# A change to a kernel

A Trainium2 kernel in raw Bass. Each change is traced through the code before it is run; then its result is given, and at the end why.

## The inputs

From the reference program:

~~~python
D_MODEL = 1024
BATCH = 1
SEQ = 512
DEPTH = 2
DEC_BATCH = 8
DEC_SEQ = 1
PAST_LEN = 1024
PAGE_SIZE = 128
N_MIXERS = 2
N_NSA_LAYERS = (DEPTH + 1) // 2
N_SSM_LAYERS = DEPTH // 2
N_HEADS = 16
HEAD_DIM = 64
N_KV_HEADS = 4
GROUP = N_HEADS // N_KV_HEADS
CMP_BLOCK = 32
CMP_STRIDE = 16
CMP_RATIO = CMP_BLOCK // CMP_STRIDE
SEL_BLOCK = 64
TOP_N = 16
WINDOW = 512
Q_CHUNK = 64
ROPE_THETA = 10000.0
Q_W = N_HEADS * HEAD_DIM
KV_W = N_KV_HEADS * HEAD_DIM
IN_W = Q_W + 6 * KV_W + 3 * N_HEADS
SSM_GROUP = 16
SSM_GROUPS = D_MODEL // SSM_GROUP
SSM_STATE = 64
D_FF = 4 * D_MODEL
EPS = 1e-6
NEG = -1e30
FORCE = 1e9
kernel_name = 'nsa_s5_hybrid_decoder_step'
~~~

The reference program's inputs, by name, type and shape:

~~~text
x_prompt: float32 [1, 512, 1024]
x_sample: float32 [8, 1, 1024]
cache_kv_cmp: float32 [1, 80, 128, 2, 4, 64]
cache_kv_sel: float32 [1, 80, 128, 2, 4, 64]
cache_kv_win: float32 [1, 8, 512, 2, 4, 64]
state_ssm: float32 [1, 8, 2, 64, 64]
page_table: int32 [8, 8]
norm_g: float32 [2, 4, 1024]
mlp_w1: float32 [2, 1024, 4096]
mlp_w2: float32 [2, 4096, 1024]
nsa_w_in: float32 [1, 1024, 2608]
nsa_w_o: float32 [1, 1024, 1024]
nsa_cmp_w1: float32 [1, 2, 2048, 64]
nsa_cmp_w2: float32 [1, 2, 64, 64]
nsa_cmp_pe: float32 [1, 2, 32, 64]
s5_a_re: float32 [1, 64, 64]
s5_a_im: float32 [1, 64, 64]
s5_log_dt: float32 [1, 64]
s5_b_re: float32 [1, 64, 64, 16]
s5_b_im: float32 [1, 64, 64, 16]
s5_c_re: float32 [1, 64, 16, 64]
s5_c_im: float32 [1, 64, 16, 64]
s5_d: float32 [1, 1024]
s5_w_glu: float32 [1, 1024, 1024]
s5_b_glu: float32 [1, 1024]
~~~

## The kernel

This version passes the check below. Parts that the changes do not touch are left out, as marked.

~~~python
from contextlib import ExitStack, contextmanager
import numpy as np
import concourse.bass as bass
from concourse import mybir
F32 = mybir.dt.float32
I32 = mybir.dt.int32
ACT = mybir.ActivationFunctionType
ALU = mybir.AluOpType
AX = mybir.AxisListType
P = 128
D = 1024
SEQ = 512
NB = 8
T = SEQ + NB
HALF = T // 2
KD = D // P
QT = SEQ // P
DFF = 4 * D
KF = DFF // P
NH, HD, NKV, GRP = 16, 64, 4, 4
KVW = NKV * HD
ROW = 2 * KVW
PAST, PAGE = 1024, 128
NPAGE = PAST // PAGE
POOL_PAGES = (5 * NB * NPAGE + 3) // 4
WIN = 512
STRIDE = 16
NSUB = PAST // STRIDE
NCS = NSUB - 1
NSUBP = SEQ // STRIDE
NCP = NSUBP - 1
SELB = 64
NSEL = PAST // SELB + 1
# ... lines 34 to 36 left out
G, CH, NS = 64, 16, 64
GP = G // 2
L = 8
NCH = SEQ // L
# ... lines 41 to 65 left out
    c0, s0 = np.arange(NCS) * STRIDE, np.arange(NSEL) * SELB
# ... lines 67 to 76 left out
    def __init__(self, nc, ctx, dram):
        self.nc, self.ctx, self.dram, self.sems = nc, ctx, dram, []
        self.psum = ctx.enter_context(nc.psum_tensor("psum", [P, 8, 512], F32))
    def buf(self, name, shape, dt=F32, ctx=None):
        return (ctx or self.ctx).enter_context(self.nc.sbuf_tensor(name, shape, dt))
    def sem(self, name):
        self.sems.append(self.nc.alloc_semaphore(name=name))
        return self.sems[-1]
    @contextmanager
    def part(self):
        self.sems = []
        yield
        self.nc.clear_and_free_semaphores(self.sems)
        self.nc.all_engine_barrier()
def rows_of(t):
    return P if t < QT else NB
def stage_inputs(c):
    nc, ps = c.nc, c.psum
    tables, loaded, x_in = c.sem("tables_loaded"), c.sem("const_loaded"), [c.sem(f"x_in{t}") for t in range(QT + 1)]
    turned, kept = c.sem("x_turned"), c.sem("x_kept")
# ... lines 97 to 159 left out
def rms_parts(c, name, src, sq, rs, src_ready=lambda eng: None):
    nc, ps = c.nc, c.psum
    squared, added, summed, rooted, ready = (c.sem(f"{name}_{x}") for x in ("squared", "added", "summed", "rooted", "ready"))
    rs = rs[:]
    def act_part(act):
# ... lines 165 to 172 left out
    def pe_part(pe):
        pe.wait_ge(added, KD - 1)
        for h in range(2):
            mm = nc.tensor.matmul(ps[:, h, 0:HALF], c.ones[:], sq[:, 3, h * HALF:(h + 1) * HALF], start=True, stop=True)
        mm.then_inc(summed, 1)
    def dve_part(dve):
        src_ready(dve)
        for k in range(1, KD):
            dve.wait_ge(squared, k + 1)
            if k >= 2:
                dve.wait_ge(added, k - 1)
            nc.vector.tensor_add(sq[:, 3, :], sq[:, 3, :], sq[:, (k - 1) % 3, :]).then_inc(added, 1)
        dve.wait_ge(summed, 1)
        dve.wait_ge(rooted, 2)
        nc.vector.reciprocal(rs, rs).then_inc(ready, 1)
        dve.wait_ge(ready, 1)
    return act_part, pe_part, dve_part
def norm_parts(c, name, src, dst, layer, which, sq, rs):
    nc = c.nc
    act_part, pe_part, rms_dve = rms_parts(c, name, src, sq, rs)
    done = c.sem(f"{name}_done")
    def dve_part(dve):
        rms_dve(dve)
        for k in range(KD):
            col = (layer * 4 + which) * KD + k
# ... lines 198 to 395 stand in the diff
    nblk = 5
    landed = [c.sem(f"proj_w_landed{s}") for s in range(2)]
    gate_landed, table_landed = c.sem("proj_gate_w_landed"), c.sem("proj_table_landed")
    block_read, filled, freed = c.sem("proj_block_read"), c.sem("proj_bank_filled"), c.sem("proj_bank_freed")
    q_kept, swapped, swap_freed, roped = (c.sem(f"proj_{x}") for x in ("q_kept", "q_swapped", "swap_freed", "q_roped"))
    t1_sem, link, gated, written = c.sem("proj_t1"), c.sem("proj_link"), c.sem("proj_gate_exp"), c.sem("proj_written")
    with ExitStack() as mine:
        w = c.buf("proj_w", [P, 2, KD, NG], ctx=mine)
        wg = c.buf("proj_gate_w", [P, KD, 3 * NH], ctx=mine)
        tmp = c.buf("proj_tmp", [P, T], ctx=mine)
# ... lines 406 to 409 left out
        with nc.Block() as block:
            @block.sync
            def _(sp):
                for b, name in ((swap, "c_swap"), (rope_t, "c_ropeT"), (rope, "c_rope")):
                    sp.dma_start(b[:], c.dram[name]).then_inc(table_landed, 16)
                for j in range(nblk):
                    if j >= 2:
                        sp.wait_ge(block_read, j - 1)
                    sp.dma_start(w[:, j % 2], w_in[:, :, bass.ts(j, NG)]).then_inc(landed[j % 2], 16)
                sp.dma_start(wg[:], w_in[:, :, nblk * NG:]).then_inc(gate_landed, 16)
                compress_first_loads(c, sp)
                names = ("kv_cmp", "kv_sel", "kv_win")
                for b in range(3):
                    for t in range(QT + 1):
                        sp.wait_ge(roped, 8 + b * (QT + 1) + t + 1)
                        if t < QT:
                            dst = c.dram[f"{names[b]}_prompt"][0, 0, t * P:(t + 1) * P].rearrange("t s h d -> t (s h d)")
                        elif b < 2:
                            dst = c.dram[f"{names[b]}_sample"][0, :, 0].rearrange("t s h d -> t (s h d)")
                        else:
                            dst = c.dram["kv_win_sample"][0, :, WIN - 1].rearrange("t s h d -> t (s h d)")
# ... lines 431 to 435 left out
                def start_bank(k):
                    if k == 0 and step >= 6:
                        pe.wait_ge(freed, step - 5)
# ... lines 439 to 580 left out
    nc, ps = c.nc, c.psum
    units, quads = NB // 2 + 1, 4
    steps = 2 * units
    w_ready, landed, pe_turned = c.cmp_w_ready, c.cmp_landed, c.sem("cmp_pe_turned")
    raw, w1, w2, pe_rows = c.cmp_raw, c.cmp_w1, c.cmp_w2, c.cmp_pe_rows
    turned, kept, summed = c.sem("cmp_turned"), [c.sem("cmp_kept_dve"), c.sem("cmp_kept_act")], c.sem("cmp_summed")
    quad_read = c.sem("cmp_quad_read")
    shifted, added, gelued = c.sem("cmp_shifted"), c.sem("cmp_added"), c.sem("cmp_gelued")
# ... lines 589 to 594 left out
        bias = c.buf("cmp_bias", [P, 2], ctx=mine)
        tmp = c.buf("cmp_tmp", [HD, 2, 512], ctx=mine)
# ... lines 597 to 615 left out
            def _(pool):
                queries_pool(pool)
            @block.sync
            def _(sp):
                for g in range(2, NB * NPAGE // 4):
                    if g >= RQ:
                        sp.wait_ge(quad_read, g - RQ + 1)
                    load_quad(c, sp, g)
# ... lines 624 to 773 left out
    nc, ps = c.nc, c.psum
    turned, kept = c.sem("att_k_turned"), c.sem("att_k_kept")
# ... lines 776 to 780 left out
            def _(pe):
                for n in range(4):
                    kind, a = divmod(n, 2)
                    for t in range(QT):
                        mm = nc.tensor.transpose(ps[:, n, t * P:(t + 1) * P], c.kv[:, t, 1 + kind, a * P:(a + 1) * P], c.ident[:])
                    mm.then_inc(turned, 1)
            @block.vector
            def _(dve):
                for n in range(4):
                    kind, a = divmod(n, 2)
                    dve.wait_ge(turned, n + 1)
                    for to in range(2):
                        nc.vector.tensor_copy(kT[to * HD:(to + 1) * HD, kind, 2 * a, :], ps[0:HD, n, :]).then_inc(kept, 1)
            @block.scalar
            def _(act):
                for n in range(4):
                    kind, a = divmod(n, 2)
                    act.wait_ge(kept, 2 * (n + 1))
                    for to in range(2):
                        nc.scalar.copy(kT[to * HD:(to + 1) * HD, kind, 2 * a + 1, :], ps[HD:P, n, :])
        scored, masked, least_d, subbed, exped, scaled = (c.sem(f"attc_{x}") for x in ("scored", "masked", "least", "sub", "exp", "scaled"))
        turned_p, kept_p, summed, rec, gated, pmasked = (c.sem(f"attc_{x}") for x in ("turned", "kept", "summed", "rec", "gated", "pmasked"))
# ... lines 803 to 887 left out
        scored, lowered, exped, recip, scaled, turned_u, kept_u, unit_mul = (
            c.sem(f"att_{x}") for x in ("scored", "lowered", "exped", "recip", "scaled", "turned", "kept", "read"))
# ... lines 890 to 988 left out
    nc, ps = c.nc, c.psum
# ... lines 990 to 997 left out
        for which, src in enumerate((c.qT, c.qrT)):
# ... lines 999 to 1008 left out
        for which in range(2):
# ... lines 1010 to 1013 left out
    def dve_part(dve):
        dve.wait_ge(k_turned, 1)
        nc.vector.tensor_copy(c.knT[:], ps[:, 6, 0:4 * NB].rearrange("p (w a b) -> p w a b", w=2, a=2)).then_inc(k_kept, 1)
    return pool_part, pe_part, dve_part
def stage_sample_attention(c):
    nc, ps = c.nc, c.psum
# ... lines 1020 to 1023 left out
    landed = [[c.sem(f"sa_{kv}_landed{s}") for s in range(RS)] for kv in "kv"]
    written = [c.sem(f"sa_written{s}") for s in range(RS)]
    v_read = c.sem("sa_v_read")
    turned, kept, scored, s_done = c.sem("sa_turned"), c.sem("sa_kept"), c.sem("sa_scored"), c.sem("sa_scores_done")
# ... lines 1028 to 1082 left out
            def _(pool):
                for n in range(NB, 2 * NB):
                    load(pool, n)
# ... lines 1086 to 1097 left out
                def product(n):
                    b, r = divmod(n, 6)
                    part, a = divmod(r, 2)
                    pe.wait_ge(kept, n + 1)
                    nc.tensor.matmul(ps[:, part, :], c.qz[:, 1, a, b, :], kT[:, n % 4, :],
                                     start=(b == 0 and a == 0), stop=(b == NB - 1 and a == 1)).then_inc(scored, 1)
# ... lines 1104 to 1254 left out
        c.oT = c.xT
# ... lines 1256 to 1267 left out
COLS = NCH + 2 * NB
HCOLS = NCH + NB
DVE_GROUPS = 40
C_BANKS = (2, 3, 4, 7)
# ... lines 1272 to 1275 left out
    for _ in range(parts - 1):
# ... lines 1277 to 1281 left out
class Chain:
    def __init__(self, c, eng, name):
        self.eng, self.sem, self.n = eng, c.sem(name), 0
    def __call__(self, ins):
        self.n += 1
        ins.then_inc(self.sem, 1)
        self.eng.wait_ge(self.sem, self.n)
# ... lines 1289 to 1297 left out
def ssm_side(c, keep):
    nc, dram = c.nc, c.dram
# ... lines 1300 to 1303 left out
    c.ut = c.buf("ut", [P, G, COLS], ctx=keep)
    flat = c.ut[:].rearrange("p g x -> p (g x)")
    n_pw, n_bbx = 2 * (L + 1) * A_COLS, G * 2 * CH
    c.pw = flat[:, 0:n_pw].rearrange("p (i e x) -> p i e x", i=2, e=L + 1)
    c.bbx = flat[:, n_pw:n_pw + n_bbx].rearrange("p (g x) -> p g x", g=G)
# ... lines 1309 to 1320 stand in the diff
        def wide(x, n=G):
            return x.unsqueeze(2).to_broadcast([P, n, CH])
        def act_part(act):
            log_dt = dram["s5_log_dt"]
            act.dma_start(dt[:, 0:G], log_dt.to_broadcast([P, G])).then_inc(dt_loaded, 16)
            for i, name in enumerate(("s5_b_re", "s5_b_im")):
                bb = dram[name][0].rearrange("g n c -> n g c")
                act.dma_start(bx[i * NS:(i + 1) * NS], bb).then_inc(b_loaded, 16)
                act.dma_start(by[(1 - i) * NS:(2 - i) * NS], bb).then_inc(b_loaded, 16)
            act.wait_ge(dt_loaded, 16)
            for w in range(2):
                half = slice(w * NS, (w + 1) * NS)
                nc.scalar.activation(dt[half, G:], dt[half, 0:G].rearrange("p (q w) -> p w q", w=2)[:, w], ACT.Exp).then_inc(act_sem, 1)
            act.wait_ge(act_sem, 2)
            nc.scalar.activation(dt[:, 0:G], dt[:, 0:G], ACT.Exp).then_inc(act_sem, 1)
# ... lines 1336 to 1339 left out
        def dve_part(dve):
# ... lines 1341 to 1345 left out
            for shift, out in ((0.0, s2), (0.25, s3)):
# ... lines 1347 to 1349 left out
                src = z[:, 1]
                for part in split(TWO_PI, 3):
                    link(ve.scalar_tensor_tensor(out[:], s1[:], -part, src, ALU.mult, ALU.add))
                    src = out[:]
# ... lines 1354 to 1445 left out
    nc, ps = c.nc, c.psum
    dram = c.dram
# ... lines 1448 to 1453 left out
        def buf(name, shape):
            return c.buf("st_" + name, shape, ctx=mine)
# ... lines 1456 to 1458 left out
        tmp = buf("tmp", [P, G, CH])
        xc = buf("xc", [P, L, KD, COLS])
        kz = buf("kz", [P, G // 4, (2 * L - 1) * CH])
        tmp_p = c.y[:, 5:7].rearrange("p k t -> p (k t)")[:, 0:G * CH].rearrange("p (g c) -> p g c", c=CH)
# ... lines 1463 to 1501 left out
            def _(pool):
                link = Chain(c, pool, "st_pool_link")
                nc.gpsimd.memset(xc[:, :, :, NCH:], 0.0).then_inc(cleared, 1)
                nc.gpsimd.memset(kz[:], 0.0).then_inc(zeroed, 1)
                pool.wait_ge(norm[3], KD)
                pool.wait_ge(c_kept, 4)
                make_m(nc.gpsimd, link, DVE_GROUPS, G, tmp_p)
                pool.sem_inc(m_ready, 1)
# ... lines 1510 to 1558 left out
def stage_ssm(c):
    nc, ps = c.nc, c.psum
    dram = c.dram
# ... lines 1562 to 1565 left out
    with ExitStack() as mine:
        def buf(name, shape, ctx=mine):
            return c.buf("ss_" + name, shape, ctx=ctx)
# ... lines 1569 to 1586 left out
                def _(act):
                    for k in range(KD):
                        for par in range(2):
                            act.wait_ge(xk, k + 1)
                            src = ps[NS:P, k % 3 * 2:k % 3 * 2 + 2, 0:4 * COLS].rearrange("p b (q w x) -> p b q w x", q=2, w=2)
                            for b in range(2):
                                ins = nc.scalar.copy(x[par * NS:(par + 1) * NS, 1, k * 4 + b * 2:k * 4 + b * 2 + 2, :], src[:, b, :, par, :])
                        ins.then_inc(im_kept, 1)
                @block.sync
                def _(sp):
                    sp.dma_start(srow[:], dram["state_ssm"][0].rearrange("b i (q w) n -> q (b i) (w n)", w=2)).then_inc(s_in, 16)
                    for e in range(L):
                        sp.dma_start(ut[e * CH:(e + 1) * CH].rearrange("p (g k) x -> p g (k x)", k=KD),
                                     c.scratch_u.rearrange("(g c) e x -> e c g x", c=CH)[e]).then_inc(back, 16)
# ... lines 1601 to 1630 left out
                def _(dve):
                    carry(dve, nc.vector, Chain(c, dve, "ss_link"), 0, DVE_PAIRS)
                @block.gpsimd
                def _(pool):
                    carry(pool, nc.gpsimd, Chain(c, pool, "ss_pool_link"), DVE_PAIRS, GP)
                @block.sync
                def _(sp):
                    for e in range(L):
                        sp.dma_start(c.wb[e * CH:(e + 1) * CH], c.scratch_k[:, :, e * CH:e * CH + P].rearrange("g c x -> c g x")).then_inc(t_in, 16)
        hx_done, y_done, y_kept, y_sent = c.sem("ss_hx_done"), c.sem("ss_y_done"), c.sem("ss_y_kept"), c.sem("ss_y_sent")
        y_back, skipped, st_done = [c.sem(f"ss_y_back{i}") for i in range(2)], c.sem("ss_skipped"), c.sem("ss_st_done")
        st_kept, st_out, zeroed, hi_done = c.sem("ss_st_kept"), c.sem("ss_st_out"), c.sem("ss_zeroed"), c.sem("ss_hx_im_done")
        with ExitStack() as here:
# ... lines 1644 to 1647 left out
            with nc.Block() as block:
# ... lines 1649 to 1695 left out
                def _(act):
                    for k in range(KD):
                        if k >= 4:
                            act.wait_ge(y_sent, 16 * L * (k // 2 - 1))
                        for h in range(2):
                            act.wait_ge(y_done, 2 * k + h + 1)
                            nc.scalar.copy(yt[:, k // 2 % 2, h * 4:h * 4 + 4, k % 2, :],
                                           ps[:, k % 2 * 2 + h, 0:4 * HCOLS].rearrange("p (g x) -> p g x", g=4)).then_inc(y_kept, 1)
                @block.tensor
                def _(pe):
                    for k in range(KD):
# ... lines 1707 to 1709 left out
                        if k >= 2:
                            pe.wait_ge(y_kept, 2 * (k - 1))
# ... lines 1712 to 1718 left out
                    for n in range(5):
                        if n >= 2:
                            pe.wait_ge(st_kept, n - 1)
                        for j in range(4 if n < 4 else 2):
                            if n < 4:
                                b, i = divmod(n * 4 + j, 2)
                                src = x[:, i, :, NCH + NB + b]
                            else:
# ... lines 1727 to 1763 stand in the diff
    c.scratch_u = nc.dram_tensor("scratch_u", (P, L, KD * COLS), F32, kind="Internal").ap()
    c.scratch_y = nc.dram_tensor("scratch_y", (KD // 2, 8, CH, L, 2 * HCOLS), F32, kind="Internal").ap()
    with ExitStack() as tables:
        c.wb = c.buf("wb", [P, G, P], ctx=tables)
        c.mx = c.buf("mx", [P, G, L + 1, CH], ctx=tables)
        stage_ssm_tables(c, norm_parts(c, "ssm_in", c.hT, c.xT, 1, 0, c.y[:, 0:4], c.y[:, 4]))
        stage_ssm(c)
def program(nc, dram):
    with ExitStack() as ctx:
        c = Core(nc, ctx, dram)
        c.ident = c.buf("ident", [P, P])
# ... lines 1775 to 1782 left out
        c.cols = c.buf("cols", [P, 2 * KD])
        c.g_cols = c.buf("g_cols", [P, 8 * KD])
        c.ones = c.buf("ones", [P, P])
        c.eps = c.buf("eps", [P, 1])
        c.hT = c.buf("hT", [P, KD, T])
        c.xT = c.buf("xT", [P, KD, T])
        c.pages = c.buf("pages", [1, NB * NPAGE], I32)
        with c.part():
            stage_inputs(c)
        with c.part():
            stage_nsa(c)
        keep = ctx.enter_context(ExitStack())
# ... lines 1795 to 1817 stand in the diff
    ("kv_sel_prompt", (1, 1, SEQ, 2, NKV, HD)), ("kv_sel_sample", (1, NB, 1, 2, NKV, HD)),
    ("kv_win_prompt", (1, 1, WIN, 2, NKV, HD)), ("kv_win_sample", (1, NB, WIN, 2, NKV, HD)),
    ("ssm_prompt", (1, 1, 2, G, NS)), ("ssm_sample", (1, NB, 2, G, NS)),
]
def kernel(**inputs):
# ... lines 1823 to 1825 left out
    arrays, dram = {}, {}
    for name, value in [*inputs.items(), *constants().items()]:
        a = np.ascontiguousarray(value)
        arrays[f"in_{name}"] = a
        dram[name] = nc.dram_tensor(f"in_{name}", a.shape, mybir.dt.from_np(a.dtype), kind="ExternalInput").ap()
    for name, shape in OUTPUTS:
        dram[name] = nc.dram_tensor(f"out_{name}", shape, F32, kind="ExternalOutput").ap()
# ... lines 1833 to 1835 left out
~~~

## The check

Each version is built for the chip and then run in the instruction-level simulator with its race detector on. The run must end, and the outputs must be finite and agree with the reference within bounds. A version can fail by a data race, a semaphore race, a deadlock, NaN or inf, wrong values, a read of memory that it has not written, or a refusal by the build. The simulator fills memory that was never written with NaN and refuses most reads of bytes that still belong to an earlier tile. The race detector takes semaphore waits and drains, with what follows from them, as order. Queue order serves between TensorE's matmuls and transposes, except in the row-tile case below; on another engine it does not order a compute instruction's write after an earlier compute instruction's read, whatever the distance. It also counts as data races, when nothing orders them, two engines on one PSUM bank and 32-partition quadrant, reads included; two matmuls from different row tiles of one tiling mode into one bank and quadrant; and two Pool instructions in which different Q7 cores both read or both write the same 16 partitions, the cores being counted from each operand's start partition. A wait on an engine's compute instruction covers its earlier compute instructions. Most reads of SBUF or PSUM bytes last written under another tensor's name are refused, padding included.

## Change 1, to the kernel above

~~~diff
--- before.py
+++ after.py
@@ -198,198 +198,332 @@
             nc.vector.scalar_tensor_tensor(dst[:, k, :], src[:, k, :], c.g_cols[:, col:col + 1], rs[:],
                                            ALU.mult, ALU.mult).then_inc(done, 1)
     return act_part, pe_part, dve_part, done
-def residual_parts(c, name, y, layer, which, sq, rs, src_ready):
-    nc = c.nc
-    act_part, pe_part, rms_dve = rms_parts(c, name, y, sq, rs, src_ready)
-    scaled, done, done_dve = c.sem(f"{name}_scaled"), c.sem(f"{name}_done_pool"), c.sem(f"{name}_done_dve")
-    def dve_part(dve):
-        rms_dve(dve)
-        for k in range(KD):
-            col = (layer * 4 + which) * KD + k
-            nc.vector.scalar_tensor_tensor(y[:, k, :], y[:, k, :], c.g_cols[:, col:col + 1], rs[:],
-                                           ALU.mult, ALU.mult).then_inc(scaled, 1)
-            if k % 2 == 1 and k > 1:
-                dve.wait_ge(scaled, k)
-                nc.vector.tensor_add(c.hT[:, k - 1, :], c.hT[:, k - 1, :], y[:, k - 1, :]).then_inc(done_dve, 1)
-        dve.wait_ge(scaled, KD)
-        nc.vector.tensor_add(c.hT[:, KD - 1, :], c.hT[:, KD - 1, :], y[:, KD - 1, :]).then_inc(done_dve, 1)
-    def pool_part(pool):
-        for k in (0, 1, 3, 5):
-            pool.wait_ge(scaled, k + 1)
-            nc.gpsimd.tensor_add(c.hT[:, k, :], c.hT[:, k, :], y[:, k, :]).then_inc(done, 1)
-    return act_part, pe_part, dve_part, pool_part
 CK = 8
 NG = 512
-class Linear:
-    def __init__(self, c, name, weights, kt, groups, per):
-        self.c, self.name, self.weights, self.kt, self.groups, self.per = c, name, weights, kt, groups, per
-        self.nchunk = kt // CK
-        self.loads, self.ahead = groups * self.nchunk, 0
-        self.landed = [c.sem(f"{name}_w_landed{s}") for s in range(2)]
-        self.read, self.filled = c.sem(f"{name}_w_read"), c.sem(f"{name}_bank_filled")
-        self.freed = [c.sem(f"{name}_even_bank_freed"), c.sem(f"{name}_odd_bank_freed")]
-        assert per * self.nchunk % 2 == 0 and groups % per == 0
-    def load(self, sp, j):
-        self.c.nc.sync.dma_start(self.c.w[:, j % 2], self.weights(j // self.nchunk, j % self.nchunk)).then_inc(self.landed[j % 2], 16)
-    def wait_read(self, sp, j):
-        g, chunk = divmod(j, self.nchunk)
-        if chunk == self.nchunk - 1:
-            sp.wait_ge(self.filled, 8 * (g + 1))
-        else:
-            sp.wait_ge(self.read, g * (self.nchunk - 1) + chunk + 1)
-    def evacuated(self, eng):
-        for sem in self.last:
-            eng.wait_ge(sem, 4 + 8 * self.groups // len(self.last))
-    def run(self, x, evac, before=None, after=None, then=None, side=None):
-        c, nc, ps = self.c, self.c.nc, self.c.psum
-        name, kt, nchunk, per, filled, freed = self.name, self.kt, self.nchunk, self.per, self.filled, self.freed
-        w, body = c.w, per * nchunk
-        with ExitStack() as mine:
-            act_evac, dve_evac, self.last = evac(c, name, filled, freed, per, self.groups // per, mine)
-            with nc.Block() as block:
-                @block.sync
-                def _(sp):
-                    for j in range(self.ahead, self.loads):
-                        if j >= 2:
-                            self.wait_read(sp, j - 2)
-                        self.load(sp, j)
-                    if then is not None:
-                        for j in range(2):
-                            self.wait_read(sp, self.loads - 2 + j)
-                            then.load(sp, j)
-                        then.ahead = 2
-                @block.tensor
-                def _(pe):
-                    if before is not None:
-                        before[1](pe)
-                    pe.sem_inc(freed[0], 4)
-                    pe.sem_inc(freed[1], 4)
-                    with pe.Fori(0, self.groups // per) as it:
-                        for j in range(body):
-                            s, chunk = j % 2, j % nchunk
-                            pe.wait_ge(self.landed[s], it * (16 * body // 2) + 16 * (j // 2 + 1))
-                            for k in range(CK):
-                                kk = chunk * CK + k
-                                if before is not None and j == 0:
-                                    pe.wait_ge(before[3], kk + 1)
-                                for m in range(NG // P):
-                                    for h in range(2):
-                                        bank = m * 2 + h
-                                        if kk == 0:
-                                            pe.wait_ge(freed[h], it * (4 * per) + (j // nchunk) * 4 + m + 1)
-                                        mm = nc.tensor.matmul(ps[:, bank, 0:HALF], w[:, s, k, m * P:(m + 1) * P],
-                                                              x[:, kk, h * HALF:(h + 1) * HALF],
-                                                              start=(kk == 0), stop=(kk == kt - 1))
-                                        if kk == kt - 1:
-                                            mm.then_inc(filled, 1)
-                            if chunk < nchunk - 1:
-                                mm.then_inc(self.read, 1)
-                    if after is not None:
-                        after[1](pe)
-                @block.scalar
-                def _(act):
-                    if before is not None:
-                        before[0](act)
-                    if side is not None:
-                        side[0](act)
-                    act_evac(act)
-                    if after is not None:
-                        after[0](act)
-                @block.vector
-                def _(dve):
-                    if before is not None:
-                        before[2](dve)
-                    if side is not None:
-                        side[1](dve)
-                    dve_evac(dve)
-                    if after is not None:
-                        after[2](dve)
-                if after is not None:
-                    @block.gpsimd
-                    def _(pool):
-                        if side is not None:
-                            side[2](pool)
-                        after[3](pool)
-def evac_copy(dst):
-    def make(c, name, filled, freed, per, iters, mine):
-        nc, ps = c.nc, c.psum
-        def program(eng, copy, h):
-            with eng.Fori(0, iters) as it:
-                for m in range(4 * per):
-                    bank = (m % 4) * 2 + h
-                    eng.wait_ge(filled, it * (8 * per) + 2 * m + h + 1)
-                    copy(dst[:, bass.ds(it * (4 * per) + m, 1), h * HALF:(h + 1) * HALF],
-                         ps[:, bank:bank + 1, 0:HALF]).then_inc(freed[h], 1)
-        return (lambda act: program(act, nc.scalar.copy, 0)), (lambda dve: program(dve, nc.vector.tensor_copy, 1)), freed
-    return make
-def evac_sq_relu(dst):
-    def make(c, name, filled, freed, per, iters, mine):
-        nc, ps = c.nc, c.psum
-        squared = c.sem(f"{name}_squared")
-        tmp = c.buf(f"{name}_relu", [P, 4, HALF], ctx=mine)
-        def act_prog(act):
-            act.sem_inc(squared, 4)
-            with act.Fori(0, iters) as it:
-                for b in range(8 * per):
-                    act.wait_ge(filled, it * (8 * per) + b + 1)
-                    act.wait_ge(squared, it * (8 * per) + b + 1)
-                    nc.scalar.activation(tmp[:, b % 4, :], ps[:, b % 8, 0:HALF], ACT.Relu).then_inc(freed[b % 2], 1)
-        def dve_prog(dve):
-            with dve.Fori(0, iters) as it:
-                for b in range(8 * per):
-                    m, h = b // 2, b % 2
-                    dve.wait_ge(freed[h], it * (4 * per) + m + 5)
-                    nc.vector.tensor_mul(dst[:, bass.ds(it * (4 * per) + m, 1), h * HALF:(h + 1) * HALF],
-                                         tmp[:, b % 4:b % 4 + 1, :], tmp[:, b % 4:b % 4 + 1, :]).then_inc(squared, 1)
-        return act_prog, dve_prog, [squared]
-    return make
-def stage_outputs(c):
+MF = D // P
+def columns(w):
+    view = w.rearrange("(k p) n -> p k n", p=P)
+    return lambda g, chunk: view[:, chunk * CK:(chunk + 1) * CK, g * NG:(g + 1) * NG]
+def stage_mix_mlp(c, layer, w_mix, x, y, bias=None, side=None, outputs=False):
     nc, ps = c.nc, c.psum
-    turned, kept, out = c.sem("y_turned"), c.sem("y_kept"), c.sem("y_written")
+    glu = bias is not None
+    A_FILLS, U_FILLS, D_FILLS = 2 * MF, 2 * KF, 2 * MF
+    U0, D0 = A_FILLS, A_FILLS + U_FILLS
+    GROUPS_U = DFF // NG
+    NCHUNK = KF // CK
+    CHUNKS = 2 + GROUPS_U + 2 * NCHUNK
+    mix_w, up_w, down_w = columns(w_mix), columns(c.dram["mlp_w1"][layer]), columns(c.dram["mlp_w2"][layer])
+    name = f"l{layer}"
+    w_landed = [c.sem(f"{name}_w_landed{s}") for s in range(2)]
+    filled, down_read = c.sem(f"{name}_bank_filled"), c.sem(f"{name}_down_w_read")
+    gelued, mix_kept, gated = c.sem(f"{name}_gelued"), c.sem(f"{name}_mix_kept"), c.sem(f"{name}_gated")
+    relued, hid_done, down_kept = c.sem(f"{name}_relued"), c.sem(f"{name}_hidden_done"), c.sem(f"{name}_down_kept")
+    squared, added, summed, rooted, recip, scaled, joined = (
+        {r: c.sem(f"{name}_{r}_{s}") for r in ("mix", "down")}
+        for s in ("squared", "added", "summed", "rooted", "recip", "scaled", "joined"))
+    x_ready, h_squared, h_added, h_summed, h_rooted, h_recip = (
+        c.sem(f"{name}_{s}") for s in ("x_ready", "h_squared", "h_added", "h_summed", "h_rooted", "h_recip"))
+    y_turned, y_kept, y_written = c.sem(f"{name}_y_turned"), [c.sem(f"{name}_y_kept_{e}") for e in ("act", "dve")], c.sem(f"{name}_y_written")
+    def cols(h):
+        return slice(h * HALF, (h + 1) * HALF)
+    def gain(which, k):
+        at = (layer * 4 + which) * KD + k
+        return c.g_cols[:, at:at + 1]
     with ExitStack() as mine:
-        yr = c.buf("y_rows", [P, QT + 1, D], ctx=mine)
+        w = c.buf(f"{name}_w", [P, 2, CK, NG], ctx=mine)
+        hid = c.buf(f"{name}_hidden", [P, KF, T], ctx=mine)
+        tmp = c.buf(f"{name}_tmp", [P, 4, HALF], ctx=mine)
+        sq, hsq = c.buf(f"{name}_sq", [P, 2, HALF], ctx=mine), c.buf(f"{name}_hsq", [P, 2, HALF], ctx=mine)
+        acc, hacc = c.buf(f"{name}_acc", [P, 2, HALF], ctx=mine), c.buf(f"{name}_hacc", [P, 2, HALF], ctx=mine)
+        rs, hrs = c.buf(f"{name}_rs", [P, 2, HALF], ctx=mine), c.buf(f"{name}_hrs", [P, 2, HALF], ctx=mine)
+        yr = hid[:, 0:10].rearrange("p k t -> p (k t)")[:, 0:(QT + 1) * D].rearrange("p (t d) -> p t d", d=D)
+        side_act, side_dve, side_pool = side(mine, x) if side else (None, None, None)
+        y_banks = [(1, 2), (3, 5), (6, 1), (7, 2), (0, 3)]
         with nc.Block() as block:
+            @block.sync
+            def _(sp):
+                for j in range(CHUNKS):
+                    if j >= 2:
+                        p = j - 2
+                        g, chunk = divmod(p - 2 - GROUPS_U, NCHUNK)
+                        if p < 2 + GROUPS_U:
+                            sp.wait_ge(filled, 8 * (p + 1))
+                        elif chunk < NCHUNK - 1:
+                            sp.wait_ge(down_read, g * (NCHUNK - 1) + chunk + 1)
+                        else:
+                            sp.wait_ge(filled, D0 + 8 * (g + 1))
+                    if j < 2:
+                        src = mix_w(j, 0)
+                    elif j < 2 + GROUPS_U:
+                        src = up_w(j - 2, 0)
+                    else:
+                        src = down_w((j - 2 - GROUPS_U) // NCHUNK, (j - 2 - GROUPS_U) % NCHUNK)
+                    sp.dma_start(w[:, j % 2], src).then_inc(w_landed[j % 2], 16)
+                if outputs:
+                    for t in range(QT + 1):
+                        sp.wait_ge(y_kept[0], (2, 4, 8, 7, 10)[t])
+                        if t == 3:
+                            sp.wait_ge(y_kept[1], 1)
+                        dst = c.dram["y_prompt"][0, t * P:(t + 1) * P, :] if t < QT else c.dram["y_sample"][:, 0, :]
+                        sp.dma_start(dst, yr[0:rows_of(t), t, :]).then_inc(y_written, 16)
+                    sp.wait_ge(y_written, 16 * (QT + 1))
             @block.tensor
             def _(pe):
-                for i in range(2 * (QT + 1)):
-                    t, kk = i // 2, i % 2
+                def start_bank(n):
+                    if 8 <= n < U0 + 8:
+                        pe.wait_ge(mix_kept, n - 7)
+                    elif U0 + 8 <= n < D0 + 8:
+                        pe.wait_ge(relued, n - U0 - 7)
+                    elif n >= D0 + 8:
+                        pe.wait_ge(down_kept, n - D0 - 7)
+                    if n == U0 + 5:
+                        pe.wait_ge(h_rooted, 1)
+                    if n == U0 + 8:
+                        pe.wait_ge(h_rooted, 2)
+                def product(n, s, k, src, kk, last):
+                    h, m = n % 8 // 4, n % 4
+                    if kk == 0:
+                        start_bank(n)
+                    mm = nc.tensor.matmul(ps[:, n % 8, 0:HALF], w[:, s, k, m * P:(m + 1) * P], src[:, kk, cols(h)],
+                                          start=(kk == 0), stop=(kk == last))
+                    if kk == last:
+                        mm.then_inc(filled, 1)
+                    return mm
+                def sum_squares(r, h):
+                    pe.wait_ge(added[r], A_FILLS - 4 * (1 - h))
+                    nc.tensor.matmul(ps[:, 4 * h, 0:HALF], c.ones[:], acc[:, h], start=True, stop=True).then_inc(summed[r], 1)
+                def sum_h_squares(h, bank):
+                    pe.wait_ge(h_added, KD * (h + 1))
+                    nc.tensor.matmul(ps[:, bank, 0:HALF], c.ones[:], hacc[:, h], start=True, stop=True).then_inc(h_summed, 1)
+                pe.wait_ge(w_landed[0], 16)
+                for h in range(2):
+                    for k in range(KD):
+                        if glu:
+                            pe.wait_ge(gelued, h * KD + k + 1)
+                        for m in range(4):
+                            product(h * 4 + m, 0, k, x, k, KD - 1)
+                pe.wait_ge(w_landed[1], 16)
+                for h in range(2):
+                    for m in range(4):
+                        for k in range(KD):
+                            product(8 + h * 4 + m, 1, k, x, k, KD - 1)
+                        if h == 1 and m == 0:
+                            sum_squares("mix", 0)
+                for g in range(GROUPS_U):
+                    j = 2 + g
+                    pe.wait_ge(w_landed[j % 2], 16 * (j // 2 + 1))
+                    n0 = U0 + 8 * g
+                    for h in range(2):
+                        if g == 0:
+                            for k in range(KD):
+                                pe.wait_ge(x_ready, h * KD + k + 1)
+                                for m in range(4):
+                                    product(n0 + h * 4 + m, j % 2, k, x, k, KD - 1)
+                                if h == 0 and k == 0:
+                                    sum_squares("mix", 1)
+                                if h == 0 and k == 4:
+                                    sum_h_squares(0, 5)
+                                if h == 1 and k == 4:
+                                    pe.wait_ge(relued, 1)
+                                    sum_h_squares(1, 0)
+                        else:
+                            for m in range(4):
+                                for k in range(KD):
+                                    product(n0 + h * 4 + m, j % 2, k, x, k, KD - 1)
+                for g in range(2):
+                    for chunk in range(NCHUNK):
+                        j = 2 + GROUPS_U + g * NCHUNK + chunk
+                        pe.wait_ge(w_landed[j % 2], 16 * (j // 2 + 1))
+                        if g == 0:
+                            pe.wait_ge(hid_done, 16 * (chunk + 1))
+                        for h in range(2):
+                            for m in range(4):
+                                for k in range(CK):
+                                    mm = product(D0 + 8 * g + h * 4 + m, j % 2, k, hid, chunk * CK + k, KF - 1)
+                                if g == 1 and chunk == NCHUNK - 1 and h == 1 and m == 0:
+                                    sum_squares("down", 0)
+                        if chunk < NCHUNK - 1:
+                            mm.then_inc(down_read, 1)
+                def turn(t, kk, k):
                     n = rows_of(t)
-                    if i >= 4:
-                        pe.wait_ge(kept, i - 3)
-                    for k in range(4):
-                        mm = nc.tensor.transpose(ps[0:n, i % 4, k * P:(k + 1) * P],
-                                                 c.hT[:, kk * 4 + k, t * P:t * P + n], c.ident[:])
-                    mm.then_inc(turned, 1)
+                    return nc.tensor.transpose(ps[0:n, y_banks[t][kk], k * P:(k + 1) * P],
+                                               c.hT[:, kk * 4 + k, t * P:t * P + n], c.ident[:])
+                def turn_first(t):
+                    for kk in range(2):
+                        for k in range(4):
+                            mm = turn(t, kk, k)
+                        mm.then_inc(y_turned, 1)
+                if outputs:
+                    pe.wait_ge(joined["down"], KD)
+                    turn_first(0)
+                sum_squares("down", 1)
+                if outputs:
+                    turn_first(1)
+                    for kk in range(2):
+                        if kk == 1:
+                            pe.wait_ge(y_kept[0], 3)
+                        for k in range(4):
+                            pe.wait_ge(joined["down"], KD + kk * 4 + k + 1)
+                            for t in (2, 3, 4):
+                                mm = turn(t, kk, k)
+                                if k == 3:
+                                    mm.then_inc(y_turned, 1)
+            @block.scalar
+            def _(act):
+                def square(r, n, src):
+                    if n >= 2:
+                        act.wait_ge(added[r], n - 1)
+                    nc.scalar.activation(sq[:, n % 2], src, ACT.Square).then_inc(squared[r], 1)
+                def keep(r, n):
+                    act.wait_ge(filled, (D0 if r == "down" else 0) + n + 1)
+                    g, h, m = n // 8, n % 8 // 4, n % 4
+                    dst, bank = y[:, g * 4 + m, cols(h)], ps[:, n % 8, 0:HALF]
+                    if r == "mix" and glu:
+                        if n >= 4:
+                            act.wait_ge(gated, n - 3)
+                        nc.scalar.activation(tmp[:, n % 4], bank, ACT.Sigmoid, bias=bias[:, g * 4 + m:g * 4 + m + 1]).then_inc(mix_kept, 1)
+                        act.wait_ge(gated, n + 1)
+                        square(r, n, dst)
+                    else:
+                        square(r, n, bank)
+                        nc.scalar.copy(dst, bank).then_inc(mix_kept if r == "mix" else down_kept, 1)
+                def root(r, h):
+                    act.wait_ge(summed[r], h + 1)
+                    nc.scalar.activation(rs[:, h], ps[:, 4 * h, 0:HALF], ACT.Sqrt, bias=c.eps[:]).then_inc(rooted[r], 1)
+                def h_root(h, bank):
+                    act.wait_ge(h_summed, h + 1)
+                    nc.scalar.activation(hrs[:, h], ps[:, bank, 0:HALF], ACT.Sqrt, bias=c.eps[:]).then_inc(h_rooted, 1)
+                def feed(h, k0, k1):
+                    for k in range(k0, k1):
+                        act.wait_ge(joined["mix"], h * KD + k + 1)
+                        nc.scalar.mul(x[:, k, cols(h)], c.hT[:, k, cols(h)], gain(2, k)).then_inc(x_ready, 1)
+                        if h * KD + k >= 2:
+                            act.wait_ge(h_added, h * KD + k - 1)
+                        nc.scalar.activation(hsq[:, k % 2], c.hT[:, k, cols(h)], ACT.Square).then_inc(h_squared, 1)
+                if glu:
+                    for h in range(2):
+                        for k in range(KD):
+                            nc.scalar.activation(x[:, k, cols(h)], x[:, k, cols(h)], ACT.Gelu_apprx_tanh).then_inc(gelued, 1)
+                for n in range(13):
+                    keep("mix", n)
+                root("mix", 0)
+                keep("mix", 13)
+                feed(0, 0, 3)
+                keep("mix", 14)
+                feed(0, 3, 5)
+                keep("mix", 15)
+                feed(0, 5, 6)
+                root("mix", 1)
+                feed(0, 6, 8)
+                feed(1, 0, 4)
+                h_root(0, 5)
+                feed(1, 4, 8)
+                for n in range(U_FILLS):
+                    if n == 4:
+                        h_root(1, 0)
+                    act.wait_ge(relued, n + 1)
+                    nc.scalar.activation(hid[:, n // 8 * 4 + n % 4, cols(n % 8 // 4)], tmp[:, n % 4], ACT.Square).then_inc(hid_done, 1)
+                if side:
+                    side_act(act)
+                for n in range(13):
+                    keep("down", n)
+                root("down", 0)
+                for n in range(13, 16):
+                    keep("down", n)
+                if outputs:
+                    for n in range(4):
+                        t, kk = n // 2, n % 2
+                        act.wait_ge(y_turned, n + 1)
+                        nc.scalar.copy(yr[:, t, kk * 512:kk * 512 + 512], ps[:, y_banks[t][kk], :]).then_inc(y_kept[0], 1)
+                        if n == 0:
+                            root("down", 1)
+                    for n in range(6):
+                        t, kk = n % 3 + 2, n // 3
+                        if (t, kk) == (3, 1):
+                            continue
+                        act.wait_ge(y_turned, n + 5)
+                        nc.scalar.copy(yr[0:rows_of(t), t, kk * 512:kk * 512 + 512], ps[0:rows_of(t), y_banks[t][kk], :]).then_inc(y_kept[0], 1)
+                else:
+                    root("down", 1)
             @block.vector
             def _(dve):
-                for i in range(2 * (QT + 1)):
-                    t, kk = i // 2, i % 2
-                    n = rows_of(t)
-                    dve.wait_ge(turned, i + 1)
-                    nc.vector.tensor_copy(yr[0:n, t, kk * 512:kk * 512 + 512], ps[0:n, i % 4, :]).then_inc(kept, 1)
-            @block.sync
-            def _(sp):
-                for t in range(QT + 1):
-                    sp.wait_ge(kept, 2 * t + 2)
-                    dst = c.dram["y_prompt"][0, t * P:(t + 1) * P, :] if t < QT else c.dram["y_sample"][:, 0, :]
-                    sp.dma_start(dst, yr[0:rows_of(t), t, :]).then_inc(out, 16)
-                sp.wait_ge(out, 16 * (QT + 1))
-def columns(w):
-    view = w.rearrange("(k p) n -> p k n", p=P)
-    return lambda g, chunk: view[:, chunk * CK:(chunk + 1) * CK, bass.ts(g, NG)]
-def stage_mix_out(c, lin, x, evac, y, layer, up, before=None):
-    with ExitStack() as mine:
-        sq, rs = c.buf(f"mix_sq{layer}", [P, 4, T], ctx=mine), c.buf(f"mix_rs{layer}", [P, T], ctx=mine)
-        lin.run(x, evac, before=before, after=residual_parts(c, f"mix_out{layer}", y, layer, 1, sq, rs, lin.evacuated), then=up)
-def stage_mlp(c, layer, up, side=None):
-    with ExitStack() as mine:
-        hid = c.buf(f"hidden{layer}", [P, KF, T], ctx=mine)
-        sq, rs = c.buf(f"mlp_sq{layer}", [P, 4, T], ctx=mine), c.buf(f"mlp_rs{layer}", [P, T], ctx=mine)
-        down = Linear(c, f"mlp_down{layer}", columns(c.dram["mlp_w2"][layer]), KF, D // NG, 1)
-        up.run(c.xT, evac_sq_relu(hid), before=norm_parts(c, f"mlp_in{layer}", c.hT, c.xT, layer, 2, sq, rs), then=down)
-        down.run(hid, evac_copy(c.xT), side=side and side(mine), after=residual_parts(c, f"mlp_out{layer}", c.xT, layer, 3, sq, rs, down.evacuated))
-def mlp_up(c, layer):
-    return Linear(c, f"mlp_up{layer}", columns(c.dram["mlp_w1"][layer]), KD, DFF // NG, 2)
+                def add(r, n):
+                    h = n % 8 // 4
+                    if r == "mix" and glu:
+                        dve.wait_ge(mix_kept, n + 1)
+                        tile = n // 8 * 4 + n % 4
+                        nc.vector.tensor_mul(y[:, tile, cols(h)], x[:, tile, cols(h)], tmp[:, n % 4]).then_inc(gated, 1)
+                    dve.wait_ge(squared[r], n + 1)
+                    if n % 4 == 0 and n < 8:
+                        nc.vector.tensor_copy(acc[:, h], sq[:, n % 2]).then_inc(added[r], 1)
+                    else:
+                        dve.wait_ge(added[r], n)
+                        nc.vector.tensor_add(acc[:, h], acc[:, h], sq[:, n % 2]).then_inc(added[r], 1)
+                def inverse(r, h):
+                    dve.wait_ge(rooted[r], h + 1)
+                    nc.vector.reciprocal(rs[:, h], rs[:, h]).then_inc(recip[r], 1)
+                    dve.wait_ge(recip[r], h + 1)
+                def h_inverse(h):
+                    dve.wait_ge(h_rooted, h + 1)
+                    nc.vector.reciprocal(hrs[:, h], hrs[:, h]).then_inc(h_recip, 1)
+                    dve.wait_ge(h_recip, h + 1)
+                def join(r, h, s0, s1):
+                    for s in range(s0, s1):
+                        if s < KD:
+                            nc.vector.scalar_tensor_tensor(y[:, s, cols(h)], y[:, s, cols(h)], gain(1 if r == "mix" else 3, s), rs[:, h],
+                                                           ALU.mult, ALU.mult).then_inc(scaled[r], 1)
+                        if 1 <= s <= KD:
+                            k = s - 1
+                            dve.wait_ge(scaled[r], h * KD + k + 1)
+                            nc.vector.tensor_add(c.hT[:, k, cols(h)], c.hT[:, k, cols(h)], y[:, k, cols(h)]).then_inc(joined[r], 1)
+                        if s >= 3 and r == "mix":
+                            k = s - 3
+                            dve.wait_ge(h_squared, h * KD + k + 1)
+                            if k == 0:
+                                nc.vector.tensor_copy(hacc[:, h], hsq[:, k % 2]).then_inc(h_added, 1)
+                            else:
+                                dve.wait_ge(h_added, h * KD + k)
+                                nc.vector.tensor_add(hacc[:, h], hacc[:, h], hsq[:, k % 2]).then_inc(h_added, 1)
+                for n in range(13):
+                    add("mix", n)
+                inverse("mix", 0)
+                join("mix", 0, 0, 2)
+                add("mix", 13)
+                join("mix", 0, 2, 5)
+                add("mix", 14)
+                join("mix", 0, 5, 7)
+                add("mix", 15)
+                join("mix", 0, 7, KD + 3)
+                inverse("mix", 1)
+                join("mix", 1, 0, KD + 3)
+                for n in range(U_FILLS):
+                    if n % 4 == 0 and n < 8:
+                        h_inverse(n // 4)
+                    h = n % 8 // 4
+                    dve.wait_ge(filled, U0 + n + 1)
+                    if n >= 4:
+                        dve.wait_ge(hid_done, n - 3)
+                    nc.vector.scalar_tensor_tensor(tmp[:, n % 4], ps[:, n % 8, 0:HALF], 0.0, hrs[:, h], ALU.max, ALU.mult).then_inc(relued, 1)
+                if side:
+                    side_dve(dve)
+                for n in range(13):
+                    add("down", n)
+                inverse("down", 0)
+                join("down", 0, 0, 3)
+                add("down", 13)
+                join("down", 0, 3, 6)
+                add("down", 14)
+                join("down", 0, 6, KD + 1)
+                add("down", 15)
+                inverse("down", 1)
+                join("down", 1, 0, KD + 1)
+                if outputs:
+                    dve.wait_ge(y_turned, 9)
+                    nc.vector.tensor_copy(yr[:, 3, 512:1024], ps[:, y_banks[3][1], :]).then_inc(y_kept[1], 1)
+            if side:
+                @block.gpsimd
+                def _(pool):
+                    side_pool(pool)
 def stage_project(c, norm):
     nc, ps = c.nc, c.psum
     w_in = c.dram["nsa_w_in"][0].rearrange("(k p) n -> p k n", p=P)
@@ -1309,12 +1443,13 @@
     c.bby = flat[:, n_pw + n_bbx:n_pw + n_bbx + G * CH].rearrange("p (g x) -> p g x", g=G)
     c.a1p = c.buf("a1p", [P, 3, GP], ctx=keep)
     c.a8p = c.buf("a8p", [P, 3, SUP, GP], ctx=keep)
-    def parts(mine):
+    def parts(mine, spare):
         def buf(name, shape, dt=F32):
             return c.buf("sd_" + name, shape, dt, ctx=mine)
         s1, s2, s3, s4 = (buf(f"s{i}", [P, A_COLS]) for i in range(4))
         ki, z, dt, f = buf("ki", [P, A_COLS], I32), buf("z", [P, 2, A_COLS]), buf("dt", [P, A_COLS]), buf("f", [P, 2, G])
-        bx, by, tmp_p = buf("bx", [P, G, CH]), buf("by", [P, G, CH]), buf("tmp", [P, G, CH])
+        flat_spare = spare[:].rearrange("p k t -> p (k t)")
+        bx, by, tmp_p = (flat_spare[:, i * G * CH:(i + 1) * G * CH].rearrange("p (g c) -> p g c", c=CH) for i in range(3))
         q1, q2 = buf("q1", [P, GP]), buf("q2", [P, GP])
         v = buf("v", [P, 2, 8, L, CH])
         pw, al = c.pw, c.al
@@ -1727,37 +1862,6 @@
                                 src = x[:, j, :, NCH - 1]
                             mm = nc.tensor.transpose(ps[0:GP, 4 + n % 2, j * P:(j + 1) * P], src, c.ident[:])
                         mm.then_inc(st_done, 1)
-def gelu_parts(c, y):
-    nc = c.nc
-    done = c.sem("gelu_done")
-    def act_part(act):
-        for k in range(KD):
-            nc.scalar.activation(y[:, k, :], y[:, k, :], ACT.Gelu_apprx_tanh).then_inc(done, 1)
-    def nothing(eng):
-        pass
-    return act_part, nothing, nothing, done
-def evac_glu(dst, y, bias):
-    def make(c, name, filled, freed, per, iters, mine):
-        nc, ps = c.nc, c.psum
-        gated = c.sem(f"{name}_gated")
-        tmp = c.buf(f"{name}_sig", [P, 4, HALF], ctx=mine)
-        def act_prog(act):
-            act.sem_inc(gated, 4)
-            with act.Fori(0, iters) as it:
-                for b in range(8 * per):
-                    act.wait_ge(filled, it * (8 * per) + b + 1)
-                    act.wait_ge(gated, it * (8 * per) + b + 1)
-                    nc.scalar.activation(tmp[:, b % 4, :], ps[:, b % 8, 0:HALF], ACT.Sigmoid,
-                                         bias=bias[:, bass.ds(it * (4 * per) + b // 2, 1)]).then_inc(freed[b % 2], 1)
-        def dve_prog(dve):
-            with dve.Fori(0, iters) as it:
-                for b in range(8 * per):
-                    m, h = b // 2, b % 2
-                    dve.wait_ge(freed[h], it * (4 * per) + m + 5)
-                    tile, cols = bass.ds(it * (4 * per) + m, 1), slice(h * HALF, (h + 1) * HALF)
-                    nc.vector.tensor_mul(dst[:, tile, cols], y[:, tile, cols], tmp[:, b % 4:b % 4 + 1, :]).then_inc(gated, 1)
-        return act_prog, dve_prog, [gated]
-    return make
 def stage_s5(c):
     nc = c.nc
     c.scratch_k = nc.dram_tensor("scratch_k", (G, CH, (2 * L - 1) * CH), F32, kind="Internal").ap()
@@ -1795,23 +1899,13 @@
         with c.part():
             side = ssm_side(c, keep)
             with ExitStack() as mine:
-                c.w = c.buf("w0", [P, 2, CK, NG], ctx=mine)
-                out = Linear(c, "nsa_o", columns(c.dram["nsa_w_o"][0]), KD, D // NG, 2)
-                up = mlp_up(c, 0)
-                with ExitStack() as here:
-                    y = c.buf("nsa_y", [P, KD, T], ctx=here)
-                    stage_mix_out(c, out, c.oT, evac_copy(y), y, 0, up)
-                stage_mlp(c, 0, up, side)
+                y = c.buf("nsa_y", [P, KD, T], ctx=mine)
+                stage_mix_mlp(c, 0, c.dram["nsa_w_o"][0], c.oT, y, side=side)
         c.y = c.buf("ssm_y", [P, KD, T], ctx=keep)
         with c.part():
             stage_s5(c)
-        with c.part(), ExitStack() as mine:
-            c.w = c.buf("w1", [P, 2, CK, NG], ctx=mine)
-            glu = Linear(c, "glu", columns(c.dram["s5_w_glu"][0]), KD, D // NG, 2)
-            up = mlp_up(c, 1)
-            stage_mix_out(c, glu, c.y, evac_glu(c.xT, c.y, c.cols[:, KD:]), c.xT, 1, up, gelu_parts(c, c.y))
-            stage_mlp(c, 1, up)
-            stage_outputs(c)
+        with c.part():
+            stage_mix_mlp(c, 1, c.dram["s5_w_glu"][0], c.y, c.xT, bias=c.cols[:, KD:], outputs=True)
 OUTPUTS = [
     ("y_prompt", (1, SEQ, D)), ("y_sample", (NB, 1, D)),
     ("kv_cmp_prompt", (1, 1, SEQ, 2, NKV, HD)), ("kv_cmp_sample", (1, NB, 1, 2, NKV, HD)),
~~~

### Trace

1. Hunks, in order.
 - Hunk 1 drops `residual_parts`, `Linear`, the evacuators, `stage_outputs`, `stage_mix_out`, `stage_mlp` and `mlp_up`. It adds `stage_mix_mlp`, one block per layer, with buffers `w`, `hid`, `tmp`, `sq`, `hsq`, `acc`, `hacc`, `rs`, `hrs`, all eight PSUM banks, fills numbered n with bank n % 8, and the final transposes through `y_banks` into `yr`, a view of `hid`.
 - Hunk 2 moves the side tables' `bx`, `by`, `tmp_p` into `spare`, which is `x`.
 - Hunk 3 drops `gelu_parts` and `evac_glu`.
 - Hunk 4 calls the new stage for both layers, the second with `outputs=True`.

2. Weight loads. CHUNKS = 2 + 8 + 8 = 18. At j = 2, p = 0 waits `filled` 8, and chunk 0 feeds fills 0..7. At j = 11, p = 9 waits 80 = D0. At j = 12, p = 10 gives g = 0, chunk 0, so `down_read` 1. At j = 17, p = 15 gives g = 1, chunk 1, so `down_read` 1*3 + 2 = 5. PE waits 16 * (j // 2 + 1) on slot j % 2. A slot's next DMA is issued only after PE has read the previous load, so one semaphore never holds two loads in flight. This agrees.

3. Mix phase banks. Does `sum_squares("mix", 0)` overwrite bank 0 before fill 8 is read? It waits `added` 12, hence `squared` 12. On ACT the copy (or Sigmoid) of fill 8 precedes square 11, and a wait covers earlier instructions. Fill 16 then reuses bank 0, after `pe.wait_ge(x_ready, h * KD + k + 1)`, and `feed` stands after `root("mix", 0)`. Bank 4 is the same, through `x_ready` 9 and `root("mix", 1)` before `feed(0, 6, 8)`.

4. Is `x` overwritten too early by `feed`? `feed(0, ...)` follows `keep("mix", 13)`, so `filled` 14. Fills 8..11 are the last to read half 0. `feed(1, ...)` follows `keep("mix", 15)`, so all mix products are over. In the glu case DVE reads x in `tensor_mul`, and ACT waited `gated` n + 1 by the same points. The overwrite is ordered.

5. Could ACT and DVE lock in the interleave? DVE `join(mix, 0, 2, 5)` at s = 3 waits `h_squared` 1. ACT feed k = 0 needs `joined` 1 from s = 1. ACT feed k = 2 needs `joined` 3 and `h_added` 1, both from s = 3. At s = 6 DVE waits `h_squared` 4, and feed k = 3 needs `joined` 4 and `h_added` 2, from s = 4. `keep("mix", 15)` then finds `add("mix", 15)` right after s = 6. `root("mix", 1)` needs `added` 16, and PE reaches that sum after `x_ready` 1. Every step has a producer already able to run.

6. Hidden norm sums. `sum_h_squares(0, 5)` writes bank 5 after `x_ready` 5, given by ACT after keep 14, so fill 13 has been read. Fill 21 waits `h_rooted` 1. `sum_h_squares(1, 0)` waits `relued` 1, so DVE has read fill 16 from bank 0. DVE gets there after join(1), which needs only feeds. ACT calls `h_root(1, 0)` after square 3, and DVE's fills 0..3 need only `h_inverse(0)`. Fill 24 waits `h_rooted` 2. No cycle appears.

7. Up and down. `tmp` slot n % 4 is rewritten after `hid_done` n - 3. Chunk c of `hid` is tiles 8c..8c+7, which is 16 fills, and PE waits 16 * (c + 1). Fill 80 waits `relued` 57, bank 0's fill 72; fill 88 waits `down_kept` 1. Reuse of `sq` and `acc` by "down" is covered through `summed` and `rooted` of "mix".

8. Side views. 3 * 1024 floats fit in 8 * 520 = 4160. ACT and DVE start the side only after `relued` 64 and `filled` 80, so PE is done with x. Pool starts at once; its first access to `tmp_p` is in lines left out, so nothing is concluded there.

9. Space. Three 16,640-byte activations, `hid` 66,560, `w` 32,768, `ut` 20,480, `v` 8,192 and 16,640 of small work tiles come to 194,560 bytes before small tables. Growth over the old peak is about 10 KiB, and the remaining tables are partly unseen, so the total cannot be formed.

10. Output transposes. Banks: t = 0 in 1, 2; t = 1 in 3, 5; kk = 0 of t = 2, 3, 4 in 6, 7, 0; kk = 1 in 1, 2, 3. Bank 7's copy by keep 15 precedes `root("down", 1)`, on which `joined` 9 depends. Reuse of 1, 2, 3 waits `y_kept[0]` 3, the copies of (0,0), (0,1), (1,0). `y_turned` reaches 4, then 5, 6, 7, then 8, 9, 10; ACT waits n + 5 and DVE waits 9, each matching its bank.

11. Do the DMA waits match the copies? SP runs `sp.wait_ge(y_kept[0], (2, 4, 8, 7, 10)[t])`. ACT's first loop gives increments 1..4. The second loop runs n = 0..5: (2,0) gives 5, (3,0) gives 6, (4,0) gives 7, (2,1) gives 8, n = 4 is (3,1) and hits `continue`, and (4,1) gives 9. The skipped half is DVE's, which increments `y_kept[1]`, a different semaphore.

12. Is there a tenth increment? `root("down", 1)` increments `rooted`, and no other line names `y_kept[0]`. Its final value is 9. For t = 4 SP waits for 10, after t = 0..3 passed at 2, 4, 8 and 7. The `y_sample` DMA is never issued, `y_written` stays at 64, and the block's SP queue never ends.

13. Weighing. The unmatched wait is certain on every schedule in layer 1's tail. No race, bad value or illegal operand was found in the printed lines before it; the Pool side order and total space rest on unseen lines and are only possible. The forecast is a hang: SP waits for `y_kept[0]` >= 10 while ACT delivers nine.

Verdict before the run: it deadlocks (chance of passing: 4 in 100).

### Result

The version deadlocked.

~~~text
DeadlockException: Deadlock detected!
simulate(): machine quiescent with 5 timeline(s) still parked — deadlock:
  Core 0: SP is stuck at I-13400 (DMACopy, kernel.py:268): l1_y_kept_act (Sem131) is 9 and must be >= 10. Everything found on this core that adds to it has run; ACT I-15152 (TensorCopy, kernel.py:445) is the last in program order.
  Core 0: PE is stuck at I-15636 (EventSemaphore, just after kernel.py:349): barrier_Pool_Activation_PE_DVE_SP_release (Sem97) is 0 and must be >= 1. PL I-15643 (EventSemaphore, just before kernel.py:89) would add 4, but comes 1 instruction after I-15642, where PL is stuck; 1 more instruction would add to it.
  Core 0: PL is stuck at I-15642 (EventSemaphore, just before kernel.py:89): barrier_Pool_Activation_PE_DVE_SP_gather (Sem96) is 3 and must be >= 4. SP I-15639 (Drain, just after kernel.py:268) would add 1, but comes 2 instructions after I-13400, where SP is stuck; 4 more instructions would add to it.
  Core 0: DVE is stuck at I-15638 (EventSemaphore, just after kernel.py:522): barrier_Pool_Activation_PE_DVE_SP_release (Sem97) is 0 and must be >= 1. PL I-15643 (EventSemaphore, just before kernel.py:89) would add 4, but comes 1 instruction after I-15642, where PL is stuck; 1 more instruction would add to it.
  Core 0: ACT is stuck at I-15634 (EventSemaphore, just after kernel.py:445): barrier_Pool_Activation_PE_DVE_SP_release (Sem97) is 0 and must be >= 1. PL I-15643 (EventSemaphore, just before kernel.py:89) would add 4, but comes 1 instruction after I-15642, where PL is stuck; 1 more instruction would add to it.
~~~

## Trying a fix

Steps 11 and 12 found this fault: SP is parked at I-13400 because `l1_y_kept_act` (Sem131) is 9 and must be >= 10; ACT's I-15152 was its last increment. The other four timelines wait at the barrier. The repair must make the last entry 9.

~~~diff
--- before.py
+++ after.py
@@ -262,5 +262,5 @@
                 if outputs:
                     for t in range(QT + 1):
-                        sp.wait_ge(y_kept[0], (2, 4, 8, 7, 10)[t])
+                        sp.wait_ge(y_kept[0], (2, 4, 8, 7, 9)[t])
                         if t == 3:
                             sp.wait_ge(y_kept[1], 1)
~~~

The ninth ACT increment is the copy of (4, 1), and (4, 0) comes earlier on ACT, so a wait for 9 covers both halves of the `y_sample` row. For t = 3 the existing waits of 7 and `y_kept[1]` 1 already cover both halves. No buffer or bank changes. The hung run had passed every earlier stage, so only a value error or a late race report could remain hidden, which makes a pass likely. Chance of passing: 92 in 100.

The patched version passed the check.

The run confirms the tuple entry: with 9, SP issues the `y_sample` DMA after ACT's copy of (4,1), and the block ends with outputs within bounds; the patched version was not run on a chip. The patch cures the fault, adds no needless order and gives up nothing of the change. The 7 for t = 3 is one above the six that (3,0) needs, harmless because t = 2 already waited for 8.

## Why change 1 failed

The deciding rule comes from the code and the message: a wait must not exceed the sum of the increments that can reach it. A chip would hang as well (not run). The debugging-hangs page of the Trainium skill lists unsatisfiable semaphore waits among the usual causes of a kernel hang.

Before the change, `stage_outputs` had DVE make all ten copies and count each on one semaphore, `kept`, so `sp.wait_ge(kept, 2 * t + 2)` asked for at most ten.

The trace in hindsight. Steps 11 and 12 decided it.

A phrase in step 12 is false: "no other line names `y_kept[0]`". PE names it in `pe.wait_ge(y_kept[0], 3)`, which step 10 itself relies on; the true fact is that no other line increments it. The count stands.

Steps 8 and 9 left doubts on unprinted lines: Pool's first access to `tmp_p`, and the total space. The build of the failing version settles space; the pass of the patched version, which changes only the tuple, settles the Pool order for the checker.

To carry over. For any wait on a count, list every increment that can reach the semaphore before the wait must pass, skipped loop trips left out, and check the count against that sum and against the work it must cover. A change that splits the work between two engines with one semaphore each, as here, calls for a new count of both.
